# A change to a kernel

A Trainium2 kernel in Tile. Each change is traced through the code before it is run; then its result is given, and at the end why.

## The inputs

From the reference program:

~~~python
D_MODEL = 1024
BATCH = 1
SEQ = 512
DEPTH = 2
GRID_W = 64
CTX_LEN = 256
N_EVEN = (DEPTH + 1) // 2
N_ODD = DEPTH // 2
MLA_HEADS = 8
MLA_Q_RANK = 384
MLA_KV_RANK = 256
MLA_NOPE = 64
MLA_ROPE = 32
MLA_V = 64
MLA_QK = MLA_NOPE + MLA_ROPE
GQA_HEADS = 8
GQA_KV_HEADS = 2
GQA_DIM = 64
EVEN_SPLITS = (MLA_Q_RANK, MLA_KV_RANK, MLA_ROPE, GQA_HEADS * GQA_DIM,
               GQA_KV_HEADS * GQA_DIM, GQA_KV_HEADS * GQA_DIM)
EVEN_IN = sum(EVEN_SPLITS)
EVEN_MIX = MLA_HEADS * MLA_V + GQA_HEADS * GQA_DIM
MLSTM_HEADS = 8
MLSTM_QK = 64
MLSTM_V = 128
MLSTM_CONV = 3
MLSTM_CHUNK = 64
ODD_SPLITS = (2 * MLSTM_HEADS * MLSTM_QK, MLSTM_HEADS * MLSTM_V, MLSTM_HEADS * MLSTM_V, 4 * MLSTM_HEADS)
ODD_IN = sum(ODD_SPLITS)
D_FF = 2816
FFN_CONV = 3
Q_BLOCK = 128
ROPE_THETA = 10000.0
EPS = 1e-6
CHUNK = 64
N_A_LAYERS = DEPTH // 2
N_B_LAYERS = DEPTH - N_A_LAYERS
D_RNN = D_MODEL
N_LRU_BLOCKS = 8
LRU_BLOCK = D_RNN // N_LRU_BLOCKS
CONV_WIDTH = 4
LRU_C = 8.0
N_HEADS = 8
def setup_inputs(seed=0):
    out = dict(first_inputs(seed))
    for name, value in second_inputs(seed + 1).items():
        if name != "x":
            out[name + "_2"] = value
    return out
def setup_inputs(seed=0):
    import zlib
    import numpy as np
    out = dict(_drawn_inputs(seed))
    spreads = {}
    factors = {'norm1_g': 3.262,
     'ffn_conv_b': 7.068,
     'mla_qa_g': 8.0,
     'mla_kva_g': 7.062,
     'mla_q_g': 8.0,
     'mla_k_g': 8.0,
     'gqa_q_g': 8.0,
     'gqa_k_g': 8.0,
     'ml_conv_b': 7.579,
     'ml_out_g': 2.991,
     'ffn1_norm_2': 4.966,
     'ffn2_norm_2': 5.804,
     'mix_norm_2': 3.497,
     'rec_b_a_2': 8.0,
     'rec_b_x_2': 8.0,
     'kv_norm_2': 4.44,
     'k_norm_2': 8.0,
     'q_norm_2': 8.0,
     'lambda_q1_2': 6.787,
     'lambda_q2_2': 12.041,
     'sub_norm_2': 131.707}
    for name, (base, spread) in spreads.items():
        noise = np.random.default_rng([zlib.crc32(name.encode()), seed]).standard_normal(out[name].shape)
        drawn = base * np.exp(spread * noise) if base else spread * noise
        out[name] = __import__('jax').numpy.asarray(drawn.astype(out[name].dtype))
    for name, factor in factors.items():
        out[name] = (out[name] * factor).astype(out[name].dtype)
    return out
~~~

## The kernel

This version passes the check below. Parts that the changes do not touch are left out, as marked.

~~~python
import math
from contextlib import ExitStack
import numpy as np
import concourse.bacc as _bacc
import concourse.bass as bass
import concourse.tile as tile
from concourse import mybir
from concourse.bass_utils import run_bass_kernel_spmd
from concourse.masks import make_identity
F32 = mybir.dt.float32
F32R = mybir.dt.float32r
AF = mybir.ActivationFunctionType
# ... lines 13 to 16 left out
P = 128
D = 1024
NK = 8
T = 512
TC = 256
TT = T + TC
# ... lines 23 to 37 left out
def colblock(w, c0, n=P):
    return w[:, c0:c0 + n].rearrange("(k p) n -> p k n", p=P)
class Stream:
# ... lines 41 to 43 left out
        self.st, self.hl = {}, {}
    def add(self, key, ap, raw=False):
        self.req.append((key, ap, raw))
# ... lines 47 to 49 left out
        t = self.pool.tile([P, 1024], F32, tag="ws", bufs=self.nst, name=f"ws{j}")
        v = t[:, :a * b].rearrange("p (a b) -> p a b", b=b)
        self.nc.sync.dma_start(v, ap)
        self.st[j] = (t, a, b)
# ... lines 54 to 74 left out
    def advance(self, i, held):
        last = min(i - held + self.nhl - (1 if held else 2), len(self.req) - 1)
# ... lines 77 to 81 left out
    def get(self, key, held=0, lazy=False):
        i = self.i
        assert self.req[i][0] == key, (self.req[i][0], key)
        self.i += 1
        if lazy:
            assert i < self.ns
        else:
            self.advance(i, held)
        return self.hl.pop(i)
class Kernel:
    def __init__(self, tc, I, es):
        self.tc, self.nc, self.I, self.es = tc, tc.nc, I, es
        nc = self.nc
        self.cp = es.enter_context(tc.tile_pool(name="cp", bufs=1))
# ... lines 96 to 102 left out
        self.dp = es.enter_context(tc.tile_pool(name="dp", bufs=1, space=DRAM))
        self.ws = Stream(nc, self.wp, 3, 4)
        self.ada_plan, self.ada_run = [], []
# ... lines 106 to 108 left out
    def pool(self, name, side=None):
        s = ExitStack()
        p = s.enter_context(self.tc.tile_pool(name=name, bufs=1, side=side))
        return s, p
    def psum(self, **bufs):
        if self.psx is not None:
            self.psx.close()
        self.psx = ExitStack()
        self.ps = self.psx.enter_context(self.tc.tile_pool(name=self.nm("ps"), bufs=1, space=PSUM))
        self.pbufs = bufs or dict(E=1, M=2)
    def bank(self, tag):
        p, n = (self.ps2, 2) if tag == "D" else (self.ps, self.pbufs[tag])
        return p.tile([P, 2, 512] if tag in "DET" else [P, 512], F32, tag=tag, bufs=n, name=self.nm(tag))
    def dbl(self):
        self.nd += 1
        return self.bank("E" if "E" in self.pbufs and self.nd % 3 == 0 else "D")
    def mps(self):
# ... lines 126 to 131 stand in the diff
        make_identity(nc, self.ident)
        self.ones = cp.tile([P, P], F32, name="ones")
        nc.vector.memset(self.ones, 1.0)
        self.mhalf = cp.tile([P, 32], F32, name="mhalf")
        nc.vector.memset(self.mhalf, -0.5)
    def vectors(self):
# ... lines 138 to 141 left out
        row = P
        o = 0
        for name, n in VECS:
# ... lines 145 to 150 left out
            done = 0
            while done < n:
                if row == P:
# ... lines 154 to 158 left out
                    row = 0
# ... lines 160 to 169 left out
    def vcols(self, first):
        nc = self.nc
        for t, c0, n in self.vgroups[:1] if first else self.vgroups[1:]:
            q = self.mps()
            nc.tensor.transpose(q[:, :n], t[:n, :], self.ident[:n, :n])
            nc.vector.tensor_copy(self.VC[:, c0:c0 + n], q[:, :n])
    def v(self, name, i, n=1):
        o = self.vo[name] + i
        return self.VC[:, o:o + n]
# ... lines 179 to 185 left out
    def split(self, hi, lo, src, eng="v", scale=None):
        nc = self.nc
        if scale is None:
            nc.scalar.activation(hi, src, AF.Copy)
            (nc.vector if eng == "v" else nc.gpsimd).tensor_tensor(lo, src, hi, ALU.subtract)
        else:
            nc.scalar.activation(hi, src, AF.Copy, scale=scale)
            nc.vector.scalar_tensor_tensor(lo, src, scale, hi.bitcast(F32), ALU.mult, ALU.subtract)
    def fm(self, outs, w, x, nk=NK, k0=0, kw=0, first=True, last=True):
# ... lines 195 to 222 left out
    def rcols(self, acc, nt, eps=EPS, dim=D, tag="M"):
# ... lines 224 to 250 left out
    def deferred(self, gname, g0, eps=EPS):
# ... lines 252 to 255 left out
        d.acc = self.p512.tile([P, T], F32, tag="acc", bufs=1, name=self.nm("acc"))
# ... lines 257 to 284 left out
    def down512(self, key, gi, hs, scale, on_x=None):
# ... lines 286 to 304 left out
    def swiglu(self, key, d, on_x):
# ... lines 306 to 308 left out
        for gi, (m0, nm) in enumerate(GROUPS):
            for m in range(m0, m0 + nm):
# ... lines 311 to 313 left out
                if d.rB is None:
                    self.stat1(d)
                w = self.ws.get((key, "u", m))
                self.fm([(q[:, 1], sl)], w, d.x)
                if d.rB is None:
# ... lines 319 to 324 left out
                hs[m] = self.htiles()
                self.split(hs[m][0], hs[m][1], b)
# ... lines 327 to 339 stand in the diff
                a, z = k == 0, (j == nreq - 1 and kk == kc - 1)
                for t, o in zip(tiles, outs):
                    s = slice(t * P, (t + 1) * P)
                    nc.tensor.matmul(o, xh[:, off + k, s], wh[:, kk], start=a, stop=False)
                    nc.tensor.matmul(o, xh[:, off + k, s], wl[:, kk], start=False, stop=False)
                    nc.tensor.matmul(o, xl[:, off + k, s], wh[:, kk], start=False, stop=z)
            self.ada(ada)
    def plan_nat(self, key, w, c0, n, kc, hooks={}, ada=0):
        nk = w.shape[0] // P
        for j in range(nk // kc):
            if j in hooks:
                hooks[j]()
            self.ws.add((key, j), w[j * kc * P:(j + 1) * kc * P, c0:c0 + n].rearrange("(k p) n -> p k n", p=P))
            self.plan_ada(ada)
    def rec_consts(self):
# ... lines 355 to 357 left out
        y, w, s, s2, acc, e = t
# ... lines 359 to 377 left out
        I, ws = self.I, self.ws
# ... lines 379 to 406 left out
    def wout_end(self, key, x, evac, last=None):
# ... lines 408 to 416 left out
    def rec(self, d, on_x):
# ... lines 418 to 420 left out
        R = rp.tile([P, NK, T], F32, name="R")
        X = rp.tile([P, NK, T], F32, name="X")
# ... lines 423 to 425 left out
        A = p5.tile([P, NK, T], F32, tag="al", bufs=2, name="A")
# ... lines 427 to 472 left out
        after = {4: (0,), 5: (1,), 6: (2,),7:(3,),8:(4,),9:(5,), 10: (6, 7)}
# ... lines 474 to 567 left out
        I = self.I
# ... lines 569 to 575 left out
    def kv(self, d):
        nc, I = self.nc, self.I
        es, kp = self.pool("kp", "right")
        self.Kd = self.dp.tile([T, 16, 2, 64], F32, name="Kd")
# ... lines 580 to 582 left out
        raw, late = {}, []
# ... lines 584 to 603 left out
        hooks = {}
        for key in (("wk", 0), ("wk", 1), ("wv", 0), ("wv", 1)):
# ... lines 606 to 618 left out
            if key[0] == "wk":
                hooks = {t: lambda h=h, t=t: key_step(h, t) for t in range(4)}
            elif h == 0:
                late[-1][0]()
                hooks = {i: f[1] for i, f in enumerate(late)}
        es.close()
    def lam_consts(self):
        nc, cp, I = self.nc, self.cp, self.I
# ... lines 627 to 644 left out
        I = self.I
# ... lines 646 to 648 left out
    def diff(self, d, on_x):
        nc, I = self.nc, self.I
# ... lines 651 to 653 left out
        sc = ap.tile([P, 4, 16], F32, name="qsc")
# ... lines 655 to 660 left out
        kn, V, O = {}, {}, {}
        def load_v(h):
            V[h] = ap.tile([P, 4, P], F32, tag="dv", bufs=2, name=self.nm("dv"))
# ... lines 664 to 675 left out
        st = [dict() for h in range(8)]
# ... lines 677 to 698 left out
        units = [(h, i) for h in range(8) for i in range(4)]
        U = [dict(W=(i + 1) * P) for h, i in units]
        def S_(u):
# ... lines 702 to 709 left out
        def X(u):
# ... lines 711 to 722 left out
        def R(u):
# ... lines 724 to 729 left out
        def Tr(u):
# ... lines 731 to 734 left out
        def Cp(u):
# ... lines 736 to 738 left out
        def PV(u):
# ... lines 740 to 746 left out
        def Ev(u):
            h, i = units[u]
            if i == 0:
                O[h] = ap.tile([P, 4, P], F32, tag="do", bufs=2, name=self.nm("do"))
            nc.scalar.activation(O[h][:, i], U[u].pop("o"), AF.Copy, scale=U[u].pop("r")[:, 0:1])
        def piece(h, p, b):
# ... lines 753 to 761 left out
        def preT(u):
# ... lines 763 to 767 left out
        def preH(u):
            for src, hi, lo in U[u].get("pre", ()):
                nc.scalar.activation(hi, src, AF.Copy)
        def preL(u):
# ... lines 772 to 785 left out
        def n4(h):
            st[h]["f"] = b = self.bank("B")
            for t in range(4):
                nc.tensor.transpose(b[:, t * P:(t + 1) * P], O[h][:, t], self.ident)
        def n5h(h):
            nc.scalar.activation(hl[0][:, h], st[h]["f"], AF.Copy, scale=g)
        def n5l(h):
            nc.vector.scalar_tensor_tensor(hl[1][:, h], st[h].pop("f"), g, hl[0][:, h].bitcast(F32), ALU.mult,
                                           ALU.subtract)
        def last(f):
            return lambda u: f(units[u][0]) if units[u][1] == 3 else None
        def first(p):
            for src, hi, lo in piece(0, p, self.mps()):
                nc.scalar.activation(hi, src, AF.Copy)
# ... lines 800 to 806 stand in the diff
                nc.vector.scalar_tensor_tensor(r2, d.r[:, :4], 1.0 / 64, d.r[:, :4], ALU.mult, ALU.mult)
                nc.vector.tensor_scalar(r8, d.r[:, :4], 0.125, None, ALU.mult)
            for t in range(4):
# ... lines 810 to 813 left out
                else:
                    nc.scalar.activation(q, src, AF.Copy)
# ... lines 816 to 822 left out
        self.psum(A=1, B=2, V=1)
        preT(-1)
        S_(0)
        preH(-1)
        preL(-1)
        def bg(u):
            if u < 8:
# ... lines 830 to 838 stand in the diff
            nc.vector.tensor_tensor(self.xT[:, n], q, self.xT[:, n], ALU.add)
            on_x(n)
# ... lines 841 to 843 left out
    def ada_consts(self):
# ... lines 845 to 848 left out
        self.S4 = cp.tile([P, 8, 4], F32R, name="S4")
        self.split(self.S4[:, :, 0:2], self.S4[:, :, 2:4], self.S2)
        self.fold = cp.tile([4, 2], F32, name="fold")
        nc.vector.tensor_tensor(self.fold, self.ident[0:4, 0:2], self.ident[0:4, 2:4], ALU.add)
# ... lines 853 to 902 stand in the diff
        return self.A[layer][:, i, who:who + 1]
    def scale_cols(self, layer, piece, gname, name):
        t = self.cp.tile([P, 8, 2], F32, name=name)
        g = self.v(gname, layer * 8, 8).unsqueeze(2).to_broadcast([P, 8, 2])
        self.nc.vector.scalar_tensor_tensor(t, self.A[layer][:, piece * 8:piece * 8 + 8], 1.0, g, ALU.add, ALU.mult)
        return t
    def parts(self, ctx):
        r = [(0, slice(0, T), lambda n: self.xT[:, n])]
        if ctx:
            r.append((1, slice(T, TT), lambda n: self.cT[:, n]))
        return r
    def halves(self, ctx):
        if ctx:
            return self.parts(True)
# ... lines 917 to 920 left out
    def mod_sq(self, part, n):
        nc = self.nc
        who, s, x = part
        acc = self.acc[:, s]
# ... lines 925 to 932 left out
        for p, part in enumerate(self.halves(ctx)):
# ... lines 934 to 936 left out
                q = (self.mps() if p and i < 2 else self.bank("D")[:, 0])[:, :w]
# ... lines 938 to 947 left out
    def plan_cffn(self, layer, ada=()):
        self.ada_jobs(*ada)
        I = self.I
# ... lines 951 to 965 left out
    def cffn(self, layer, x, ctx, on_x, z, znext):
# ... lines 967 to 970 left out
        key = ("cf", layer)
        for gi, (m0, nm) in enumerate(GROUPS):
            for m in range(m0, m0 + nm):
                q = self.dbl()
                if ctx:
                    c = [self.mps()] if m else [self.mps(), self.bank("A")]
                    c = [c[i % len(c)][:, i * TC:(i + 1) * TC] for i in range(2)]
                jobs = []
                for i, kk in enumerate(("cg", "cu")):
                    outs = [(q[:, i], lat)]
                    if ctx:
                        outs.append((c[i], cs))
                    elif m == 0:
                        outs = [(q[:, i, h[1]], h[1]) for h in self.halves(False)]
# ... lines 985 to 1006 left out
    def cdown(self, layer, gi, hs, ctx, on_x, znext):
# ... lines 1008 to 1010 left out
        key = ("cf", layer)
# ... lines 1012 to 1017 left out
        split = gi == 3 and znext is not None
        parts = self.parts(ctx)
        for n in range(NK - NLAST if split else NK):
            w = self.ws.get((key, "d", gi, n))
            q = self.dbl()
            outs = [(q[:, i, :s.stop - s.start], s) for i, (who, s, x) in enumerate(parts)]
            mm(w, outs)
            for p, (o, _) in zip(parts, outs):
                self.add_to(p, n, o, layer, 5)
                if gi == 3:
                    on_x(p, n)
        if split:
            w = [self.ws.get((key, "d", gi, NK - NLAST + i), i) for i in range(NLAST)]
            self.last_ones(ctx, lambda i, s, q: mm(w[i], [(q, s)]), lambda p, n, q: self.add_to(p, n, q, layer, 5),
                           znext, on_x)
    def x_tile(self, t):
# ... lines 1034 to 1041 stand in the diff
        r = pool.tile([P, 6], F32, name="xr")
        q = {}
        def sq(t):
            h = raw[:, t].rearrange("p (u n) -> p u n", u=2)
# ... lines 1046 to 1048 left out
            m = self.tmp(2, tag="mb", bufs=3)
            nc.vector.tensor_tensor(m[:, 0:1], ss[:, t, 0:1], ss[:, t, 1:2], ALU.add)
            nc.vector.tensor_scalar(m[:, 0:1], m[:, 0:1], 1.0 / D, EPS, ALU.mult, ALU.add)
            nc.gpsimd.tensor_tensor(r[:, t:t + 1], m[:, 0:1], self.mhalf[:, 0:1], ALU.pow)
        def tr(t):
            nc.vector.tensor_scalar(raw[:, t], raw[:, t], r[:, t:t + 1], None, ALU.mult)
            q[t] = self.dbl().rearrange("p a b -> p (a b)")
            for n in range(NK):
                nc.tensor.transpose(q[t][:, n * P:(n + 1) * P], raw[:, t, n * P:(n + 1) * P], self.ident)
        def cp(t):
            if t % 2:
                nc.vector.tensor_copy(raw[:, t], q.pop(t))
            else:
# ... lines 1062 to 1104 stand in the diff
            for lag, f in stages:
                if 0 <= u - lag < n:
                    f(u - lag)
            if tail is not None and u >= n:
                tail(u - n)
    @staticmethod
    def finals(units, fin):
        last = len(set(t for _, t in units)) - 1
        def once(f):
            def g(u):
                if units[u][1] == last:
                    f(units[u][0])
            return g
        return tuple((5 + i, once(f)) for i, f in enumerate(fin))
# ... lines 1119 to 1125 stand in the diff
        kr6 = pC.tile([P, 6, 32], F32, name="kr6")
        esO, pO = self.pool("attO", "right")
        O = pO.tile([P, 6, D], F32, name="attO")
        esG, pG = self.pool("attG", "right")
        G = pG.tile([P, 6, 512], F32, name="rawG")
        G2 = pG.tile([P, 6, 256], F32, name="rawG2")
        scG = pG.tile([P, 6, 8], F32, name="scG")
        M2 = pG.tile([P, 6, 256], F32, name="rawM2")
        esD, pD = self.pool("attD", "right")
        Kd = pD.tile([P, 6, 2, 2, 64], F32, name="gkd")
        esM, pM = self.pool("attM", "right")
        M = pM.tile([P, 6, 384], F32, name="rawM")
        es7, p7 = self.pool("p7", "left")
        x = (p7.tile([P, NK, TT], F32R, name="x7h"), p7.tile([P, NK, TT], F32R, name="x7l"))
        for t in range(6):
            nc.sync.dma_start(O[:, t], self.x_tile(t))
        self.consts()
        self.vcols(True)
        self.ada_consts()
        self.start(x, O, pM)
# ... lines 1146 to 1149 left out
        g_gq = self.bcast(I["gqa_q_g"][0], 64, "ggq", pD)
        g_gk = self.bcast(I["gqa_k_g"][0], 64, "ggk", pD)
        tq = self.rope_loads(pD, "rope64_c", "rope64_s", 64, 4, "tq")
# ... lines 1153 to 1158 stand in the diff
            self.headms(q, 8, 64, ss[:, :8])
# ... lines 1160 to 1166 stand in the diff
                a = self.tmp(512, tag="tb").rearrange("p (h n) -> p h n", n=64)
                self.rope(a, qv, tq[0][:, t], tq[1][:, t], 2, "ta", out2=qv)
                a = self.tmp(512, tag="tb")[:, 0:128].rearrange("p (h n) -> p h n", n=64)
                self.rope(a, kv, tk[0][:, t], tk[1][:, t], 2, "ta", out2=kv)
# ... lines 1171 to 1178 stand in the diff
            self.rope_gain(tk, g_gk, 2)
            self.rope_gain(tmq, g_mq[:, 64:96], 2)
            self.rope_gain(tmk, g_mk[:, 64:96], 2)
        ss = pC.tile([P, 6, 2], F32, name="lss")
        r = pC.tile([P, 6, 2], F32, name="lr")
        LM, LN = (M, M2), (384, 256)
        def lstat(t, i):
            s = self.tmp(512, tag="sq")
            nc.scalar.activation(s[:, :LN[i]], LM[i][:, t], AF.Square, accum_out=ss[:, t, i:i + 1])
        def lnorm(i):
            self.powm(r[:, :, i], ss[:, :, i], 1.0 / LN[i], EPS, 6)
            for t in range(6):
# ... lines 1191 to 1202 stand in the diff
                        nc.vector.tensor_copy(dst[:, t, d0:d0 + m], o[t][:, c0:c0 + m])
                    else:
                        nc.scalar.activation(dst[:, t, d0:d0 + m], o[t][:, c0:c0 + m], AF.Copy)
                if g == 2:
                    lstat(t, 0)
            if g == 2:
                lnorm(0)
        es7.close()
        esL, pL = self.pool("attL", "left")
        lh = pL.tile([P, 5, TT], F32R, name="lath")
        ll = pL.tile([P, 5, TT], F32R, name="latl")
        esg, pg = self.pool("attg", "left")
        kh = pg.tile([P, 2, TT], F32R, name="gkh")
        kl = pg.tile([P, 2, TT], F32R, name="gkl")
        for c in range(3):
            b = self.dbl().rearrange("p a b -> p (a b)")
# ... lines 1219 to 1237 stand in the diff
            if h % 2 or i == 1:
                return []
# ... lines 1240 to 1245 left out
            for t in range(t0, t1):
                nc.tensor.transpose(b[:, (t - t0) * P:(t - t0 + 1) * P], G[:, t, h // 2 * P:(h // 2 + 1) * P], self.ident)
            r = []
            for c in range(2):
                o = slice(t0 * P, t1 * P)
                r.append((b[c * 64:c * 64 + 64, :(t1 - t0) * P],
# ... lines 1252 to 1263 left out
        def scores_g(h, t, b, c0, c1):
# ... lines 1265 to 1267 left out
        def prep_m(h, i, b):
# ... lines 1269 to 1271 left out
            if i < 2:
                for t in range(4):
                    nc.tensor.transpose(b[0:96, t * P:(t + 1) * P], (Q, K)[i][:, t, h], self.ident)
                return [(b[0:96], [z[0:96, i, 0:T] for z in qk])]
            for j in range(4):
                nc.tensor.transpose(b[0:96, j * P:(j + 1) * P], (Q, K)[j // 2][:, 4 + j % 2, h], self.ident)
            return [(b[0:96].rearrange("p (i q) -> p i q", i=2), [z[0:96, :, T:] for z in qk])]
        def scores_m(h, t, b, c0, c1):
            (qh, kh_), (ql, kl_) = ((z[:, 0], z[:, 1]) for z in st[8 + h]["qk"])
            ts_ = slice(t * P, (t + 1) * P)
            o = b[:, c0:c1]
# ... lines 1283 to 1289 stand in the diff
            U = [dict(W=768 if t < 4 else 256) for h, t in units]
            def S(u):
                h, t = units[u]
                d = U[u]
                d["s"] = b = self.bank("D").rearrange("p a b -> p (a b)")
                if t == 4 and h < 7:
                    U[u - 1]["pre"] = prep(h + 1, 2, b[:, 0:512])
                if d["W"] == 768:
                    scores(h, t, b, 0, 512)
                scores(h, t, b, 512, 768)
            def X(u):
                h, t = units[u]
# ... lines 1302 to 1310 left out
            def R(u):
                z = U[u]["z"]
                nc.vector.reciprocal(z[:, 0:1], z[:, 0:1])
            def Tr(u):
# ... lines 1315 to 1331 left out
            def PV(u):
                h, t = units[u]
                d = U[u]
                d["o"] = q = self.bank("V")[:, 0:64]
                p = d.pop("p")
                j0 = 6 - d["W"] // P
                for j in range(j0, 6):
                    nc.tensor.matmul(q, p[:, j * P:(j + 1) * P], value(h, j), start=j == j0, stop=j == 5)
            def Ev(u):
                h, t = units[u]
                d = U[u]
                nc.vector.tensor_scalar(O[:, t, c0 + h * 64:c0 + h * 64 + 64], d.pop("o"), d.pop("z")[:, 0:1], None,
                                        ALU.mult)
            def preT(u):
# ... lines 1346 to 1356 stand in the diff
                        nc.vector.tensor_tensor(dst[1], src, dst[0], ALU.subtract)
            for i in range(3):
                U[0]["pre"] = prep(0, i, self.bank("AAV"[i]))
# ... lines 1360 to 1370 stand in the diff
        Q = pN.tile([P, 6, 8, 96], F32, name="mq")
        K = pN.tile([P, 6, 8, 96], F32, name="mk")
        V = pN.tile([P, 6, 8, 64], F32, name="mv")
        w = [self.ws.get(("aq", k), k) for k in range(3)]
        late = None
        for t in range(6):
            b = self.dbl()
            bf = b.rearrange("p a b -> p (a b)")
            s = slice(t * P, (t + 1) * P)
            for k in range(3):
                wh, wl = w[k][0][:, 0], w[k][1][:, 0]
                for c0, c1 in ((0, 512), (512, 768)):
                    o = bf[:, c0:c1]
                    nc.tensor.matmul(o, lh[:, k, s], wh[:, c0:c1], start=k == 0, stop=False)
# ... lines 1385 to 1404 left out
        for t in range(6):
# ... lines 1406 to 1427 left out
            kp = self.tmp(32, tag="kp").unsqueeze(1)
            krv = kr.unsqueeze(1)
            if t < 4:
                self.rope(kp, krv, tmk[0][:, t], tmk[1][:, t], 2, "kp2")
            else:
                nc.vector.tensor_tensor(kp, krv, g_mk[:, 64:96].unsqueeze(1), ALU.mult)
            if late is not None:
                late()
            def late(t=t, r8=r8, kp=kp, bv=bv):
                nc.vector.tensor_tensor(K[:, t, :, 0:64], bv[:, :, 0], r8.unsqueeze(2).to_broadcast([P, 8, 64]),
                                        ALU.mult)
                nc.gpsimd.tensor_tensor(K[:, t, :, 64:96], kp.to_broadcast([P, 8, 32]),
# ... lines 1440 to 1494 stand in the diff
        w = I["ml_w_in"][0]
        for c in (4, 5, 6, 7, 0, 1, 2, 3):
# ... lines 1497 to 1499 left out
        for h in range(2):
            self.plan_nat(("mv", h), w, 1024 + h * 512, 512, 2, ada=2)
# ... lines 1502 to 1504 left out
    def ml_gates(self, x, pg):
        nc, I = self.nc, self.I
        R = 40
        st = []
# ... lines 1509 to 1524 left out
        f, i, e, F, U = (pg.tile([R, TT], F32, name=f"mg{k}") for k in "fieFU")
# ... lines 1526 to 1529 left out
        nc.scalar.activation(e, e, AF.Exp, scale=-1.0)
# ... lines 1531 to 1571 left out
    def ml_in(self, x, es7, z, openx):
        nc, I = self.nc, self.I
# ... lines 1574 to 1581 left out
        def job(c, lazy=False):
            q = self.dbl()
            outs = [(q[:, 0], lat)] + ([(q[:, 1, :TC], cs)] if c >= 4 else [])
# ... lines 1585 to 1596 left out
        first = [job(4, True), job(5, True)]
        self.fm_side(first, x, z.late)
        self.esc.close()
        self.acc = self.px.tile([P, T], F32, name="accm")
# ... lines 1601 to 1603 left out
        for c in (6, 7, 0, 1, 2, 3):
            outs, w = job(c)
# ... lines 1606 to 1626 left out
    def ml_heads(self, x, esi, pi, es7, openx):
        nc = self.nc
        esp, pp = self.pool("mlp", "left")
        st = [dict() for h in range(8)]
        units = [(h, j) for h in range(8) for j in range(4)]
        U = [dict(c=TC + P * j, Wf=TC + P * (j + 1), Wb=P * (4 - j) + TC) for h, j in units]
        def til(shape, tag, bufs, dt=F32, pool=None):
# ... lines 1634 to 1673 left out
        def S_(u):
# ... lines 1675 to 1692 left out
        def M(u):
# ... lines 1694 to 1706 left out
        def R(u):
# ... lines 1708 to 1713 left out
        def Tr(u):
# ... lines 1715 to 1723 left out
        def PV(u):
# ... lines 1725 to 1740 left out
        def n3(h):
            O = st[h]["O"]
            nc.vector.tensor_tensor(O, O, st[h].pop("r")[:, :4].unsqueeze(2).to_broadcast([P, 4, P]), ALU.mult)
        def n4(h):
            st[h]["f"] = b = self.bank("B")
            O = st[h].pop("O")
# ... lines 1747 to 1757 left out
        def last(f):
            return at(3, f)
# ... lines 1760 to 1775 left out
        self.psum(T=1, V=1, B=1)
# ... lines 1777 to 1790 left out
        self.psum(M=2, A=2)
        part = self.parts(False)[0]
# ... lines 1793 to 1803 left out
    def main(self, out):
        nc, tc, es, I = self.nc, self.tc, self.es, self.I
        f1, f2 = "ffn1_w_%s_2", "ffn2_w_%s_2"
        def plan_sw(key, f, layer):
            self.plan_swiglu(key, I[f % "gate"][layer], I[f % "up"][layer], I[f % "down"][layer])
        self.plan_start()
        self.plan_attn()
        self.plan_cffn(0, ada=((0, 5), (1, 1), (1, 0), (1, 2), (1, 4)))
        self.plan_mlstm(ada=(3, 5))
# ... lines 1813 to 1816 left out
        self.plan_kv()
        plan_sw("c", f1, 1)
# ... lines 1819 to 1839 stand in the diff
        esh.close()
        z1.run(x7)
        def open5():
            self.p512 = es.enter_context(tc.tile_pool(name="p512", bufs=1))
# ... lines 1844 to 1851 left out
        self.psum()
# ... lines 1853 to 1860 left out
        d5.acc = d4.acc
# ... lines 1862 to 1883 left out
    def mod_norm(self, layer, psc, psh, gname, ctx):
# ... lines 1885 to 1887 left out
        z.r, z.q, ts = {}, {}, {}
# ... lines 1889 to 1929 left out
        def run(x):
            z.x = x
            chunks(0, x, (0, 1))
            stats(1)
            chunks(0, x, (2, 3))
            diag(1)
            chunks(0, x, (4, 5, 6, 7))
# ... lines 1937 to 1940 left out
        z.stats, z.bcast, z.run, z.late = stats, bcast, run, late
# ... lines 1942 to 1947 left out
def axial(n_tokens, rot):
    rows = n_tokens // 64
    row = np.repeat(np.arange(rows), 64).astype(np.float32)
# ... lines 1951 to 1977 left out
    data = {n: np.ascontiguousarray(inputs[n]) for n in _DATA}
# ... lines 1979 to 1987 left out
~~~

## The check

Each version is built for the chip and then run in the instruction-level simulator with its race detector on. The run must end, and the outputs must be finite and agree with the reference within bounds. A version can fail by a data race, a semaphore race, a deadlock, NaN or inf, wrong values, a read of memory that it has not written, or a refusal by the build. The simulator fills memory that was never written with NaN and refuses most reads of bytes that still belong to an earlier tile. Tile gives a tile its slot at its first write; tiles of one tag take their slots in the order in which the code first writes them, while other ready work may be reordered; a deadlock over slots is found when the kernel is built.

## Change 1, to the kernel above

~~~diff
--- before.py
+++ after.py
@@ -126,6 +126,8 @@
         return self.bank("M")
     def tmp(self, n, dt=F32, tag=None, bufs=2):
         return self.tp.tile([P, n], dt, tag=tag or f"t{n}", bufs=bufs, name=self.nm("t"))
+    def warm(self, func):
+        self.nc.scalar.activation(self.tmp(2, tag="mb", bufs=3), self.ones[:, 0:2], func)
     def consts(self):
         nc, cp = self.nc, self.cp
         self.ident = cp.tile([P, P], F32, name="ident")
@@ -327,13 +329,15 @@
                 if m == m0 and gi:
                     self.down512(key, gi - 1, hs, 0.5)
         self.down512(key, 3, hs, 0.5, on_x)
-    def nat(self, key, nreq, x, tiles, outs, off=0, hooks={}, ada=0):
+    def nat(self, key, nreq, x, tiles, outs, off=0, hooks={}, extra={}, ada=0):
         nc = self.nc
         xh, xl = x
         for j in range(nreq):
             if j in hooks:
                 hooks[j]()
             wh, wl = self.ws.get((key, j))
+            if j in extra:
+                extra[j]()
             kc = wh.shape[1]
             for kk in range(kc):
                 k = j * kc + kk
@@ -800,7 +804,7 @@
                 nc.vector.tensor_tensor(lo, src, hi, ALU.subtract)
         for h in range(2):
             o = self.four()
-            hooks = {1: lambda: first(1), 2: lambda: first(2), 3: lambda: first(0)} if h else {}
+            hooks = {1: lambda: first(1), 2: lambda: first(2), 3: lambda: (first(0), self.warm(AF.Exp))} if h else {}
             self.nat(("wq", h), 4, d.x, range(4), o, hooks=hooks)
             if h == 0:
                 self.stat1(d)
@@ -830,9 +834,9 @@
                 (qnorm if u % 2 else qsq)(1, u // 2)
             if u == 8:
                 late[0]()
-        self.pipeline(len(units), ((3, Cp), (1, preH), (8, last(n5h)), (0, X), (1, R), (1, preL), (8, last(n5l)),
+        self.pipeline(len(units), ((3, Cp), (1, preH), (9, last(n5h)), (0, X), (1, R), (1, preL), (9, last(n5l)),
                                    (5, Ev), (5, last(n1)), (6, last(n2)), (7, last(n3)), (0, bg),
-                                   (-1, S_), (0, preT), (7, last(n4)), (2, Tr), (4, PV)),
+                                   (-1, S_), (0, preT), (8, last(n4)), (2, Tr), (4, PV)),
                       lambda i: self.wout_k("wo", hl, i) if i < NK - 1 else None)
         self.psum()
         def evac(n, q):
@@ -853,50 +857,50 @@
         self.A = [cp.tile([P, 48, 2], F32, name=f"ada{i}") for i in range(2)]
         self.pending = []
     def ada_jobs(self, *pieces):
-        for p in pieces:
-            for h in p[2:] or (0, 1):
-                for j in range(4):
-                    self.ada_plan.append((p[0], p[1], h, j))
-                    self.ada_run.append((p[0], p[1], h, j))
+        for layer, piece, *part in pieces:
+            for c0, n in (part,) if part else ((0, 4), (4, 4)):
+                for j in range(n):
+                    self.ada_plan.append((layer, piece, c0, n, j))
+                    self.ada_run.append((layer, piece, c0, n, j))
     def plan_ada(self, n):
         for i in range(min(n, len(self.ada_plan))):
-            layer, piece, h, j = self.ada_plan.pop(0)
-            c0 = piece * D + h * 512
-            w = self.I["ada_w"][layer]
-            self.ws.add(("ada", layer, piece, h, j),
-                        w[j * 2 * P:(j + 1) * 2 * P, c0:c0 + 512].rearrange("(k p) n -> p k n", p=P))
+            job = self.ada_plan.pop(0)
+            layer, piece, c0, n, j = job
+            k = 8 // n
+            o = piece * D + c0 * P
+            self.ws.add(("ada",) + job, self.I["ada_w"][layer][j * k * P:(j + 1) * k * P, o:o + n * P]
+                        .rearrange("(k p) n -> p k n", p=P))
     def ada(self, n, flush=True):
         nc = self.nc
         for i in range(n):
             if not self.ada_run or self.ws.req[self.ws.i][0] != ("ada",) + self.ada_run[0]:
                 return
-            layer, piece, h, j = self.ada_run.pop(0)
+            layer, piece, c0, n, j = job = self.ada_run.pop(0)
             if j == 1:
                 self.ada_flush()
             if j == 0:
                 self.ada_q = self.bank("A" if "A" in self.pbufs else "M")
-            q = self.ada_q
-            w = self.ws.get(("ada", layer, piece, h, j))
-            for kk in range(2):
-                k = 2 * j + kk
-                nc.tensor.matmul(q[0:4], self.S4[:, k], w[0][:, kk], start=k == 0, stop=False)
-                nc.tensor.matmul(q[0:4], self.S4[:, k], w[1][:, kk], start=False, stop=k == 7)
-            if j == 3:
+            q = self.ada_q[0:4, :n * P]
+            w = self.ws.get(("ada",) + job)
+            for kk in range(8 // n):
+                k = 8 // n * j + kk
+                nc.tensor.matmul(q, self.S4[:, k], w[0][:, kk], start=k == 0, stop=False)
+                nc.tensor.matmul(q, self.S4[:, k], w[1][:, kk], start=False, stop=k == 7)
+            if j == n - 1:
                 row = self.tmp(512, tag="arow", bufs=1)
-                nc.scalar.activation(row[0:4], q[0:4], AF.Copy)
-                self.pending.append((layer, piece, h, row))
+                nc.scalar.activation(row[0:4, :n * P], q, AF.Copy)
+                self.pending.append((layer, piece * 8 + c0, n, row))
                 if flush:
                     self.ada_flush()
     def ada_flush(self):
         nc = self.nc
-        for layer, piece, h, row in self.pending:
+        for layer, i, n, row in self.pending:
             q = self.bank("A" if "A" in self.pbufs else "M")
-            for j in range(4):
+            for j in range(n):
                 nc.tensor.matmul(q[:, 2 * j:2 * j + 2], row[0:4, j * P:(j + 1) * P], self.fold, start=True, stop=True)
-            i = piece * 8 + h * 4
-            b = self.v("ada_b", layer * 48 + i, 4)
-            nc.vector.tensor_tensor(self.A[layer][:, i:i + 4], q[:, 0:8].rearrange("p (j u) -> p j u", u=2),
-                                    b.unsqueeze(2).to_broadcast([P, 4, 2]), ALU.add)
+            b = self.v("ada_b", layer * 48 + i, n)
+            nc.vector.tensor_tensor(self.A[layer][:, i:i + n], q[:, 0:2 * n].rearrange("p (j u) -> p j u", u=2),
+                                    b.unsqueeze(2).to_broadcast([P, n, 2]), ALU.add)
         self.pending = []
     def mod(self, layer, piece, n, who):
         i = piece * 8 + n
@@ -1034,8 +1038,8 @@
         I = self.I
         return I["x"][0, t * P:(t + 1) * P, :] if t < 4 else I["ctx"][0, (t - 4) * P:(t - 3) * P, :]
     def plan_start(self):
-        self.ada_jobs((0, 1, 0), (0, 0, 0), (0, 1, 1), (0, 0, 1), (0, 2), (0, 4), (0, 3))
-        self.plan_ada(8)
+        self.ada_jobs(*((0, p, c0, 2) for c0 in (0, 2, 4, 6) for p in (1, 0)), (0, 2), (0, 4), (0, 3))
+        self.plan_ada(6)
     def start(self, x, raw, pool):
         nc = self.nc
         ss = pool.tile([P, 6, 2], F32, name="xss")
@@ -1062,43 +1066,49 @@
                 nc.scalar.activation(raw[:, t], q.pop(t), AF.Copy)
         self.pipeline(6, ((0, sq), (1, tr), (2, cp)))
         self.a10 = pool.tile([P, 8, 2], F32, name="a10")
-        self.start_half(x, raw, 0)
-    def start_half(self, x, raw, h):
-        nc = self.nc
-        self.ada(8, False)
+        self.start_part(x, raw, 0)
+    def start_part(self, x, raw, c0):
+        nc = self.nc
+        self.ada(2 if c0 else 4, False)
         self.ada_flush()
-        s = slice(4 * h, 4 * h + 4)
-        g = self.v("norm1_g", 4 * h, 4).unsqueeze(2).to_broadcast([P, 4, 2])
-        nc.vector.scalar_tensor_tensor(self.a10[:, s], self.A[0][:, 8 + 4 * h:12 + 4 * h], 1.0, g, ALU.add, ALU.mult)
+        s = slice(c0, c0 + 2)
+        g = self.v("norm1_g", c0, 2).unsqueeze(2).to_broadcast([P, 2, 2])
+        nc.vector.scalar_tensor_tensor(self.a10[:, s], self.A[0][:, 8 + c0:10 + c0], 1.0, g, ALU.add, ALU.mult)
         ts = {}
-        def affine(i):
-            n = 4 * h + i
-            ts[i] = self.tmp(TT, tag="ca", bufs=3)
-            out = ts[i].rearrange("p (t s) -> p t s", s=P)
+        def affine(n):
+            ts[n] = self.tmp(TT, tag="ca", bufs=3)
+            out = ts[n].rearrange("p (t s) -> p t s", s=P)
             for who, c in ((0, slice(0, 4)), (1, slice(4, 6))):
                 nc.vector.tensor_scalar(out[:, c], raw[:, c, n * P:(n + 1) * P], self.a10[:, n, who:who + 1],
                                         self.mod(0, 0, n, who), ALU.mult, ALU.add)
-        def parts(i):
-            self.split(x[0][:, 4 * h + i], x[1][:, 4 * h + i], ts.pop(i))
-        self.pipeline(4, ((0, affine), (1, parts)))
+        for n in (c0, c0 + 1):
+            affine(n)
+        for n in (c0, c0 + 1):
+            self.split(x[0][:, n], x[1][:, n], ts.pop(n))
+        if c0 < 6:
+            self.ada(2, False)
     def plan_attn(self):
         I = self.I
         w = I["att_w_in"][0]
         for g, (c0, n) in enumerate(((672, 384), (1056, 384), (0, 384), (384, 288))):
-            self.plan_nat(("ai", g), w, c0, n, 2, hooks={} if g else {2: lambda: self.plan_ada(8)},
-                          ada=(0, 2, 2, 0)[g])
-        self.plan_ada(8)
+            self.plan_nat(("ai", g), w, c0, n, 2, hooks={} if g else {j: lambda n=n: self.plan_ada(n) for j, n in ((1, 4), (2, 4), (3, 2))},
+                          ada=(0, 1, 1, 1)[g])
         wq, wk = I["mla_w_qb"][0], I["mla_w_kvb"][0]
         for k in range(3):
             self.ws.add(("aq", k), wq[k * P:(k + 1) * P].unsqueeze(1))
         for k in range(2):
             self.ws.add(("ak", k), wk[k * P:(k + 1) * P].unsqueeze(1))
         wo = I["att_w_out"][0]
+        def x1(tiles):
+            for t in tiles:
+                self.ws.add(("x1", t), self.x_tile(t).unsqueeze(1), raw=True)
+        x1(range(4))
         for n in range(NK):
             self.ws.add(("ao", n), colblock(wo, n * P))
+            if n < 6:
+                self.plan_ada(2)
             if n == 0:
-                for t in range(6):
-                    self.ws.add(("x1", t), self.x_tile(t).unsqueeze(1), raw=True)
+                x1(range(4, 6))
     @staticmethod
     def pipeline(n, stages, tail=None):
         for u in range(n + max(l for l, _ in stages)):
@@ -1119,7 +1129,7 @@
     def six(self):
         ds = [self.dbl() for _ in range(3)]
         return [d[:, i] for d in ds for i in range(2)]
-    def attn(self):
+    def attn(self, openx):
         nc, I = self.nc, self.I
         esC, pC = self.pool("attC", "right")
         scM = pC.tile([P, 6, 8], F32, name="scM")
@@ -1153,6 +1163,7 @@
         tk = self.rope_loads(pD, "rope64_c", "rope64_s", 64, 4, "tk")
         tmq = self.rope_loads(pC, "rope32_c", "rope32_s", 32, 4, "tmq")
         tmk = self.rope_loads(pC, "rope32_c", "rope32_s", 32, 4, "tmk")
+        gscales = []
         def gnorm(t):
             q, k = G[:, t], G2[:, t, 0:128]
             ss = self.tmp(16, tag="ss16")
@@ -1160,7 +1171,6 @@
             self.headms(k, 2, 64, ss[:, 8:10])
             r = self.tmp(16, tag="rh16")
             self.powm(r[:, :10], ss[:, :10], 1.0 / 64, EPS, 10)
-            nc.vector.tensor_scalar(scG[:, t], r[:, :8], 0.125, None, ALU.mult)
             qv, kv = q.rearrange("p (h n) -> p h n", n=64), k.rearrange("p (h n) -> p h n", n=64)
             rk = r[:, 8:10].unsqueeze(2).to_broadcast([P, 2, 64])
             if t < 4:
@@ -1171,8 +1181,16 @@
             else:
                 nc.vector.tensor_tensor(qv, qv, g_gq.unsqueeze(1).to_broadcast([P, 8, 64]), ALU.mult)
                 nc.vector.tensor_tensor(kv, kv, g_gk.unsqueeze(1).to_broadcast([P, 2, 64]), ALU.mult)
-            for u in range(2):
-                (nc.vector if u else nc.gpsimd).tensor_tensor(Kd[:, t, :, u], kv, rk, ALU.mult)
+            def scales():
+                nc.vector.tensor_scalar(scG[:, t], r[:, :8], 0.125, None, ALU.mult)
+                for u in range(2):
+                    (nc.vector if u else nc.gpsimd).tensor_tensor(Kd[:, t, :, u], kv, rk, ALU.mult)
+            gscales.append(scales)
+        def gstep(t):
+            if gscales:
+                gscales.pop()()
+            if t < 6:
+                gnorm(t)
         def tables():
             nc.vector.tensor_tensor(g_mq[:, 0:64], g_mq[:, 0:64], g_mk[:, 0:64], ALU.mult)
             self.rope_gain(tq, g_gq, 2)
@@ -1191,12 +1209,14 @@
                 nc.gpsimd.tensor_scalar(LM[i][:, t], LM[i][:, t], r[:, t, i:i + 1], 1.0, ALU.mult, ALU.mult)
         cuts = (((G, 0, 0, 384),), ((G, 384, 0, 128), (G2, 0, 128, 256)),
                 ((M, 0, 0, 384),), ((M2, 0, 0, 256), (kr6, 0, 256, 32)))
-        hooks = ({2: lambda: self.start_half(x, O, 1)}, {0: lambda: (self.vcols(False), tables())},
-                 {j: lambda t=j: gnorm(t) for j in range(4)}, {0: lambda: gnorm(4), 1: lambda: gnorm(5)})
+        hooks = ({j: lambda j=j: self.start_part(x, O, 2 * j) for j in (1, 2, 3)}, {})
+        extra = ({}, {0: lambda: (self.vcols(False), tables())}, {j: lambda t=j: gstep(t) for j in range(4)},
+                 {j: lambda t=j + 4: gstep(t) for j in range(3)})
         for g, cut in enumerate(cuts):
             n = sum(c[3] for c in cut)
             o = self.six()
-            self.nat(("ai", g), 4, x, range(6), [b[:, :n] for b in o], hooks=hooks[g], ada=(0, 2, 2, 0)[g])
+            self.nat(("ai", g), 4, x, range(6), [b[:, :n] for b in o], hooks=hooks[g > 0], extra=extra[g],
+                     ada=(0, 1, 1, 1)[g])
             for t in range(6):
                 for dst, d0, c0, m in cut:
                     if t % 2:
@@ -1219,19 +1239,18 @@
             for t in range(6):
                 nc.tensor.transpose(b[:, t * P:(t + 1) * P], M[:, t, c * P:(c + 1) * P], self.ident)
             self.split(lh[:, c], ll[:, c], b[:, :TT], scale=self.v("mla_qa_g", c))
-            self.ada(2)
         esM.close()
         for c in range(2):
             b = self.dbl().rearrange("p a b -> p (a b)")
             for t in range(6):
                 nc.tensor.transpose(b[:, t * P:(t + 1) * P], Kd[:, t, c].rearrange("p u n -> p (u n)"), self.ident)
             self.split(kh[:, c], kl[:, c], b[:, :TT])
-            self.ada(2)
         esD.close()
-        for t in range(6):
-            lstat(t, 1)
-        lnorm(1)
         st = {}
+        def kv_norm():
+            for t in range(6):
+                lstat(t, 1)
+            lnorm(1)
         def prep_g(h, i, b):
             if (i == 1 and 2 <= h < 4) or (i == 2 and h == 3):
                 return lat_kv(h, i, b)
@@ -1283,7 +1302,7 @@
             nc.tensor.matmul(o, qh[0:96, ts_], kh_[0:96, c0:c1], start=True, stop=False)
             nc.tensor.matmul(o, qh[0:96, ts_], kl_[0:96, c0:c1], start=False, stop=False)
             nc.tensor.matmul(o, ql[0:96, ts_], kh_[0:96, c0:c1], start=False, stop=True)
-        def run(prep, scores, value, sc, c0):
+        def run(prep, scores, value, sc, c0, then=None, more=None):
             self.psum(A=2, B=1, V=1)
             esW, pW = self.pool(self.nm("attW"), "left")
             units = [(h, t) for h in range(8) for t in range(6)]
@@ -1346,11 +1365,15 @@
                 h, t = units[u]
                 if t < 2 and h < 7:
                     U[u]["pre"] = prep(h + 1, t, self.bank("A"))
+                elif more is not None and 2 <= t < 4 and 2 <= h < 6:
+                    U[u]["pre"] = more(h - 2, t - 2, self.bank("A"))
             def preH(u):
                 for src, dst, *g in U[u].get("pre", ()):
                     nc.scalar.activation(dst[0], src, AF.Copy, scale=g[0] if g else 1.0)
             def preL(u):
                 for src, dst, *g in U[u].pop("pre", ()):
+                    if len(dst) == 1:
+                        continue
                     if g:
                         nc.vector.scalar_tensor_tensor(dst[1], src, g[0], dst[0].bitcast(F32), ALU.mult, ALU.subtract)
                     else:
@@ -1360,11 +1383,14 @@
                 preH(0)
                 preL(0)
             S(0)
+            if then is not None:
+                then()
             self.pipeline(len(units), ((2, CpB), (1, preH), (0, X), (1, R), (2, CpA), (4, Ev), (1, preL),
                                        (-1, S), (0, preT), (1, Tr), (3, PV)))
             esW.close()
             self.psum()
-        run(prep_g, scores_g, lambda h, j: G2[:, j, 128 + h // 4 * 64:192 + h // 4 * 64], scG, 512)
+        run(prep_g, scores_g, lambda h, j: G2[:, j, 128 + h // 4 * 64:192 + h // 4 * 64], scG, 512,
+            kv_norm)
         esg.close()
         esG.close()
         esN, pN = self.pool("attN", "right")
@@ -1440,55 +1466,69 @@
                                         r8.unsqueeze(2).to_broadcast([P, 8, 32]), ALU.mult)
         late()
         esL.close()
+        openx()
         esm, pm = self.pool("attm", "right")
-        run(prep_m, scores_m, lambda h, j: V[:, j, h], scM, 0)
+        def x1(t, i, b):
+            if i == 0:
+                st["x1"] = self.ws.get(("x1", t))[:, 0]
+            for n in range(4):
+                c = (4 * i + n) * P
+                nc.tensor.transpose(b[:, n * P:(n + 1) * P], st["x1"][:, c:c + P], self.ident)
+            return [(b.rearrange("p (n s) -> p n s", s=P), (self.xT[:, 4 * i:4 * i + 4, t * P:(t + 1) * P],))]
+        run(prep_m, scores_m, lambda h, j: V[:, j, h], scM, 0, more=x1)
         esm.close()
         esN.close()
         self.O = O
         return esO, esC
-    def attn_out(self, esO, openx, z, done):
-        nc = self.nc
-        openx()
+    def attn_out(self, esO, z, done):
+        nc = self.nc
+        self.esc, pc = self.pool("pc", "left")
+        self.cT = pc.tile([P, NK, TC], F32, name="cT")
+        self.acc = pc.tile([P, TT], F32, name="accm")
         eh, ph = self.pool("aoh", "left")
         xh = ph.tile([P, NK, TT], F32R, name="aoxh")
         xl = ph.tile([P, NK, TT], F32R, name="aoxl")
+        w0 = self.ws.get(("ao", 0))
+        self.ada(2, False)
         for t in range(6):
             b = self.dbl().rearrange("p a b -> p (a b)")
             for n in range(NK):
                 nc.tensor.transpose(b[:, n * P:(n + 1) * P], self.O[:, t, n * P:(n + 1) * P], self.ident)
+            if t > 3:
+                self.load_x1(t)
             o = slice(t * P, (t + 1) * P)
             self.split(xh[:, :, o], xl[:, :, o], b.rearrange("p (n q) -> p n q", q=P))
         for e in esO:
             e.close()
+        self.psum(M=2, A=2)
         parts = self.parts(True)
         for n in range(NK - NLAST):
-            w = self.ws.get(("ao", n))
+            w = self.ws.get(("ao", n)) if n else w0
             q = self.bank("D")
             outs = ((q[:, 0], slice(0, T)), (q[:, 1, :TC], slice(T, TT)))
             self.fm(outs, w, (xh, xl))
-            if n == 0:
-                self.load_x1()
+            if n:
+                self.ada(2, False)
             for p, (o, _) in zip(parts, outs):
                 self.add_to(p, n, o, 0, 2)
                 self.mod_sq(p, n)
+        self.ada_flush()
         w = [self.ws.get(("ao", NK - NLAST + i), i) for i in range(NLAST)]
         self.last_ones(True, lambda i, s, q: self.fm([(q, s)], w[i], (xh, xl)),
                        lambda p, n, q: self.add_to(p, n, q, 0, 2), z, self.mod_sq)
         done()
         eh.close()
-    def load_x1(self):
-        nc = self.nc
-        for t in range(6):
-            w = self.ws.get(("x1", t))[:, 0]
-            q = self.dbl().rearrange("p a b -> p (a b)")
-            for n in range(NK):
-                nc.tensor.transpose(q[:, n * P:(n + 1) * P], w[:, n * P:(n + 1) * P], self.ident)
-            o = self.xT[:, :, t * P:(t + 1) * P] if t < 4 else self.cT[:, :, (t - 4) * P:(t - 3) * P]
-            qv = q.rearrange("p (n s) -> p n s", s=P)
-            if t % 2:
-                nc.vector.tensor_copy(o, qv)
-            else:
-                nc.scalar.activation(o, qv, AF.Copy)
+    def load_x1(self, t):
+        nc = self.nc
+        w = self.ws.get(("x1", t), 1)[:, 0]
+        q = self.dbl().rearrange("p a b -> p (a b)")
+        for n in range(NK):
+            nc.tensor.transpose(q[:, n * P:(n + 1) * P], w[:, n * P:(n + 1) * P], self.ident)
+        o, qv = self.cT[:, :, (t - 4) * P:(t - 3) * P], q.rearrange("p (n s) -> p n s", s=P)
+        if t % 2:
+            nc.vector.tensor_copy(o, qv)
+        else:
+            nc.scalar.activation(o, qv, AF.Copy)
     def plan_mlstm(self, ada=()):
         I, ws = self.I, self.ws
         self.ada_jobs(*((1, p) for p in ada))
@@ -1819,21 +1859,17 @@
         self.plan_diff()
         plan_sw("d", f2, 1)
         self.vectors()
-        esO = self.attn()
         def openx():
             self.px = es.enter_context(tc.tile_pool(name="px", bufs=1))
             self.xT = self.px.tile([P, NK, T], F32, name="xT")
-            self.esc, pc = self.pool("pc", "left")
-            self.cT = pc.tile([P, NK, TC], F32, name="cT")
-            self.acc = pc.tile([P, TT], F32, name="accm")
+        esO = self.attn(openx)
         z = self.mod_norm(0, 4, 3, "norm2_g", True)
         x7 = []
         def done():
             es7, p7 = self.pool("p7b", "right")
             x7[:] = p7.tile([P, NK, TT], F32R, name="x7h"), p7.tile([P, NK, TT], F32R, name="x7l"), es7
             z.run(x7)
-        self.psum(M=2, A=2)
-        self.attn_out(esO, openx, z, done)
+        self.attn_out(esO, z, done)
         esh, self.hp = self.pool("hp0", "right")
         z1 = self.mod_norm(1, 1, 0, "norm1_g", True)
         self.cffn(0, x7[:2], True, self.mod_sq, z, z1)
~~~

### Trace

1. Hunks, in order.
- `warm`: ScalarE write to a `mb` scratch tile (3 slots).
- `nat`: `extra` callbacks after `ws.get`.
- `diff`: `warm(AF.Exp)` at j=3, and lags for `n4`, `n5h` and `n5l` one later.
- `ada_jobs`, `plan_ada`, `ada`, `ada_flush`: jobs become (layer, piece, c0, n, j); PSUM `A`/`M`, tag `arow`.
- `plan_start`, `start_part`, `plan_attn`: new request order on the weight stream.
- `attn`: `scales` deferred through `gstep`, `kv_norm` moved to `then`.
- `run`: parameters `then` and `more`; `preT` and `preL` gain branches; bank `A`.
- `x1`: transposes into `xT` during the MLA pass. `openx` is earlier.
- `attn_out`, `load_x1`: `cT` and `acc` made here, `ada` interleaved, `psum(M=2, A=2)` later.

2. `warm`: reads `ones`, written in `consts`; writes a [P,2] tile nobody reads. SBUF to SBUF on ScalarE is legal. `diff` lags: `n4` at 8, `n5h` and `n5l` at 9. In a step, the 9-lag stages serve the unit whose `n4` ran the step before, so `st[h]["f"]` exists. `O[h]` with 2 buffers: head h is read at lag 8 of its unit 3, i.e. step 4h+11. Head h+2's first `Ev` is at step 4h+13. Closed.

3. Ada shapes. For n=2: k=4 blocks by 256 columns = 1024, the `ws` tile width. For n=4: 2 by 512 = 1024. `start=k == 0` and `stop=k == 7` hold: n=2 gives j=0 k 0..3, j=1 k 4..7. With n=2, j==1 flushes the earlier pending row, then appends its own; `arow` has 1 slot, and the flush precedes the next row's write. Closed.

4. Does the start order match? `get` asserts `self.req[i][0] == key`.
- `plan_ada(6)`: pieces 1 and 0 at c0=0, then piece 1 at c0=2. `start_part(0)` takes `ada(4)` then `ada(2)`: 6.
- Hooks for g=0 plan 4, 4, 2. `start_part` at c0=2 takes 2+2, at c0=4 2+2, at c0=6 only 2.
- Total planned 40: 16 in the parts, 12 in groups 1 to 3 (`(0, 1, 1, 1)` times 4), 12 left for `ao`.
Closed so far.

5. Gain columns: `self.A[0][:, 8 + c0:10 + c0]` is flushed before use at c0 = 0, 2, 4, 6. At c0=0, `ada(4)` leaves piece 0 pending and `ada_flush` lands it. At c0=2, piece 1 was completed by the preceding `ada(2, False)` and is flushed at j==1 of the next job. Closed.

6. `gstep`: t=0 norms 0; t=1 runs `scales` of 0 and norms 1; t=6 runs `scales` of 5. `r` has tag `rh16` with 2 slots and its last read is one step later; the next tile is written only after `scales` in code order. `Kd` for t=5 is written at group 3, j=2, before its transposes. `kv_norm` runs in `then`, before the pipeline calls `prep_g` for the next heads; `lat_kv` needs 2 <= h < 4. Closed.

7. `ao` requests: ao0, 2 ada, x1 4, x1 5, then ao1, 2 ada, up to ao5, 2 ada. The run takes ao0, `ada(2, False)`, two `load_x1`, then `if n:` `ada(2, False)` for n in 1 to 7-NLAST. This matches exactly with NLAST of 2; its definition is left out, so this step cannot decide.

8. `ada_q` across a bank change: job (0,4,4,4) takes j=0,1 before `self.psum(M=2, A=2)` and j=2,3 after it. `pbufs` is then the default E=1, M=2, so `ada_q` lies in a pool that is closed mid accumulation. No new `M` or `A` tile is written by the printed lines before j=3 completes. What the builder does with such a tile is not printed, so this remains a possible fault only.

9. Stream while w0 is held: ao0 is index i, ada i+1 and i+2, x1 i+3 and i+4. At x1 5 `last` = i+4-1+4-1 = i+6. Raw items are not split into the pairs counted by `nhl`, if the left-out lines hold to that; then w0, i+5 and i+6 are live, three of four. No failure shown.

10. `x1` in the MLA pass: `more(h - 2, t - 2, ...)` for h=2..5, t=2,3 gives tiles 0..3, halves 0,1; the stream has x1 0..3 right after `ak`. The target `self.xT[:, 4 * i:4 * i + 4, t * P:(t + 1) * P]` is [P,4,128], equal to the source; ScalarE reads PSUM, legal. `preL` skips a 1-tuple. `xT` exists since `openx()` precedes the run. The data itself is sound.

11. Does the new `"pre"` entry meet another one? `S` holds
`if t == 4 and h < 7:` `U[u - 1]["pre"] = prep(h + 1, 2, b[:, 0:512])`.
The entry goes to unit (h,3). `preT` now holds
`elif more is not None and 2 <= t < 4 and 2 <= h < 6:` `U[u]["pre"] = more(h - 2, t - 2, self.bank("A"))`, which for t=3 is also unit (h,3).

12. Hand run, h=2: units are 6h+t, so (2,3) is u=15 and (2,4) is u=16.
- Step 15: `(-1, S)` calls `S(16)`, which sets `U[15]["pre"]` to the list from `prep(3, 2, ...)`.
- Step 15, later in the same tuple: `(0, preT)` calls `preT(15)`, which assigns `U[15]["pre"]` anew with the `xT` entry. It is an assignment, not an extension.
- Step 16: `preH(15)` and `preL(15)` see only the `xT` entry.
For t=2 (u=14) `S(15)` sets nothing, so that half is clean. For h=0,1 and h=6 the branch is not taken, so `prep(h+1, 2)` survives for heads 1, 2, 7. For heads 3, 4, 5 and 6 it is lost.

13. What was lost? `prep_m(h, 2, b)` returns the evacuation to `[z[0:96, :, T:] for z in qk]`: context columns 512..767 of both Q and K, hi and lo. The cases i=0,1 write only `0:T`. No other printed line writes columns T onward.

14. Who reads them? `scores(h, t, b, 512, 768)` runs for every unit, using `kh_[0:96, c0:c1]` and `kl_[0:96, c0:c1]` with c0=512. The first is head 3, t=0, in `S(18)` at step 17. So TensorE reads bytes of head 3's tiles that were never written for that head. The allocation (lines 1269 to 1271) is left out; with per-head tiles in rotating slots, those bytes still carry an earlier head's data or the fill. With tiles kept for the whole pass, stale finite keys would give wrong values instead.

15. Could ordering rescue it? Both assignments occur while the program is being traced, so no schedule restores the list. The transposes into the D bank are issued with no reader.

16. Forecast: the overwrite of `U[15]["pre"]` is certain on every schedule and met at head 3 of the MLA pass, before `attn_out`. The `psum` switch under `ada_q` and the NLAST count could show at build time but rest on unseen lines. The expected failure is a read of unwritten or earlier-tile bytes by the MLA scores.

Verdict before the run: it reads memory that it has not written, or goes out of bounds (chance of passing: 4 in 100).

### Result

The version read memory that it had not written, or went out of bounds.

~~~text
RuntimeError: Attempt to read data for sbuf tensor mqh_797_4102 (id: 687) accessed memory that's potentially conflicting with
  - mqh_690_3723 (line 1289, 
~~~

## Trying a fix

Steps 11 to 14 found this fault. `mqh_797_4102` is the tile read, `mqh_690_3723` the conflicting one. Line 1289 belongs to the latter and falls in the gap of `prep_m`; the message is cut there. The repair must keep both evacuations of unit (h,3).

~~~diff
--- before.py
+++ after.py
@@ -1367,5 +1367,5 @@
                     U[u]["pre"] = prep(h + 1, t, self.bank("A"))
                 elif more is not None and 2 <= t < 4 and 2 <= h < 6:
-                    U[u]["pre"] = more(h - 2, t - 2, self.bank("A"))
+                    U[u]["pre"] = U[u].get("pre", []) + more(h - 2, t - 2, self.bank("A"))
             def preH(u):
                 for src, dst, *g in U[u].get("pre", ()):
~~~

`S(16)` runs before `preT(15)`, so the joined list holds both the context columns of Q and K and the `xT` half. `preH` and `preL` walk every entry, and the 1-tuple is still skipped. The sources lie in separate `D` and `A` banks, so no bank is added. Remaining risks, hidden so far: `ada_q` is used after its pool closes at `psum(M=2, A=2)`, and the request order depends on the left-out `NLAST`, which must likely be 2. Chance of passing: 80 in 100.

The patched version passed the check.

The run confirms that keeping both lists at unit (h,3) removes the refused read; the patched version was not run on a chip. The patch cures the fault, adds no ordering and gives up no part of the change. The two risks in the forecast, `ada_q` after its pool closes and the left-out `NLAST`, did not fail this check, but no run tested those hunks alone. The try's placing of line 1289 follows from the hunk headers: the lines of `prep_m` stand 19 further down in the changed file, so this is line 1270 of the listing, in the gap from 1269 to 1271. The text of that line is not printed.

## Why change 1 failed

The rule comes from the code and the stated check: a plain assignment to a dictionary key drops what stood there, and most reads of bytes still owned by an earlier tile are refused, as the MLA scores' read was here. Before the change, `preT` assigned `"pre"` only for `t < 2`, while `S` assigned it only for unit (h,3), so the two never met. A chip would be harmed: the list is lost while the program is built, so scores would use stale keys and queries (not run).

The trace in hindsight. Steps 11 and 12 decided it: two assignments to one `"pre"` key at unit 15, with `S` ahead of `preT` in the stage tuple.

The refusal over an earlier tile's bytes answers step 14's doubt about the left-out allocation: the tiles likely take rotating slots. The patched version keeps the `psum` switch under `ada_q` (step 8) and the NLAST count (step 7), and passes, so neither fails this check. Step 9 rested on left-out lines of the stream, and step 13's search covers printed lines alone.

To carry over. When a change gives a per-unit dictionary slot a second writer, list every (unit, key) that each stage assigns, in the order of the stage tuple, and check whether one assignment replaces work still waiting to be consumed.
